# A change to a kernel

A Trainium2 kernel in Tile for eight cores. Each change is traced through the code before it is run; then its result is given, and at the end why.

## The reference

~~~python
import jax, jax.numpy as jnp
from jax import lax
import numpy as np
D_MODEL = 1024
BATCH = 1
SEQ = 1024
DEPTH = 2
N_MIXERS = 2
RMS_EPS = 1e-6
LN_EPS = 1e-5
GMLP_EXPAND = 2
GMLP_WIDTH = GMLP_EXPAND * D_MODEL
GMLP_CHUNK = 128
GMLP_GROUPS = 8
GMLP_GROUP_WIDTH = GMLP_WIDTH // GMLP_GROUPS
HEAD_DIM = 64
HEADS_PER_GROUP = D_MODEL // HEAD_DIM
DILATED_GROUPS = ((128, 1), (512, 4), (2048, 16))
N_DIL_GROUPS = len(DILATED_GROUPS)
ATTN_WIDTH = HEADS_PER_GROUP * HEAD_DIM
ATTN_BLOCK = 128
ROPE_THETA = 10000.0
N_A_LAYERS = (DEPTH + 1) // 2
N_B_LAYERS = DEPTH // 2
kernel_name = "hybrid_gmlp_dilated_attn_trunk"
def rms_norm(x, gain):
    xf = x.astype(jnp.float32)
    y = xf * lax.rsqrt(jnp.mean(xf * xf, axis=-1, keepdims=True) + RMS_EPS)
    return (y * gain.astype(jnp.float32)).astype(x.dtype)
def layer_norm(x, gain, bias):
    xf = x.astype(jnp.float32)
    mu = jnp.mean(xf, axis=-1, keepdims=True)
    var = jnp.mean(jnp.square(xf - mu), axis=-1, keepdims=True)
    y = (xf - mu) * lax.rsqrt(var + LN_EPS)
    return (y * gain.astype(jnp.float32) + bias.astype(jnp.float32)).astype(x.dtype)
def rope_tables(seq_len):
    inv_freq = 1.0 / (ROPE_THETA ** (jnp.arange(0, HEAD_DIM, 2, dtype=jnp.float32) / HEAD_DIM))
    ang = jnp.arange(seq_len, dtype=jnp.float32)[:, None] * inv_freq[None, :]
    return jnp.cos(ang), jnp.sin(ang)
def apply_rope(t, cos, sin):
    tf = t.astype(jnp.float32)
    t1, t2 = tf[..., : HEAD_DIM // 2], tf[..., HEAD_DIM // 2:]
    c = cos[None, :, None, :]
    s = sin[None, :, None, :]
    return jnp.concatenate([t1 * c - t2 * s, t2 * c + t1 * s], axis=-1).astype(t.dtype)
def gmlp_mixer(h, w_in, ln_g, ln_b, w_s, b_s, w_out):
    B, S, _ = h.shape
    proj = h @ w_in
    uv = jax.nn.gelu(proj[..., : 2 * GMLP_WIDTH], approximate=False)
    z = proj[..., 2 * GMLP_WIDTH:]
    u, v = uv[..., :GMLP_WIDTH], uv[..., GMLP_WIDTH:]
    v = layer_norm(v, ln_g, ln_b)
    n_chunks = S // GMLP_CHUNK
    vc = v.reshape(B, n_chunks, GMLP_CHUNK, GMLP_GROUPS, GMLP_GROUP_WIDTH)
    causal = jnp.tril(jnp.ones((GMLP_CHUNK, GMLP_CHUNK), dtype=bool))
    w_masked = jnp.where(causal[None], w_s, jnp.zeros_like(w_s))
    sv = jnp.einsum('gts,bnsgc->bntgc', w_masked, vc) + jnp.transpose(b_s)[None, None, :, :, None]
    sv = sv.reshape(B, S, GMLP_WIDTH)
    y = u * sv * jax.nn.silu(z)
    return y @ w_out
def dilated_window_attention(q, k, v, window, dilation):
    B, S, H, Dh = q.shape
    steps = window // dilation
    L = S // dilation
    Lp = ((L + ATTN_BLOCK - 1) // ATTN_BLOCK) * ATTN_BLOCK
    N = Lp // ATTN_BLOCK
    def to_blocks(t):
        t = t.reshape(B, L, dilation, H, Dh).transpose(0, 2, 1, 3, 4)
        t = jnp.pad(t, ((0, 0), (0, 0), (0, Lp - L), (0, 0), (0, 0)))
        return t.reshape(B, dilation, N, ATTN_BLOCK, H, Dh)
    qb, kb, vb = to_blocks(q), to_blocks(k), to_blocks(v)
    pad_prev = ((0, 0), (0, 0), (1, 0), (0, 0), (0, 0), (0, 0))
    kk = jnp.concatenate([jnp.pad(kb, pad_prev)[:, :, :-1], kb], axis=3)
    vv = jnp.concatenate([jnp.pad(vb, pad_prev)[:, :, :-1], vb], axis=3)
    scale = 1.0 / np.sqrt(HEAD_DIM)
    scores = jnp.einsum('brnihk,brnjhk->brnhij', qb.astype(jnp.float32), kk.astype(jnp.float32)) * scale
    i_idx = jnp.arange(ATTN_BLOCK)[:, None]
    j_idx = jnp.arange(2 * ATTN_BLOCK)[None, :]
    n_idx = jnp.arange(N)[:, None, None]
    rel = ATTN_BLOCK + i_idx - j_idx
    valid = (rel >= 0) & (rel <= steps)
    valid = valid[None] & ((n_idx - 1) * ATTN_BLOCK + j_idx[None] >= 0)
    scores = jnp.where(valid[None, None, :, None], scores, -jnp.inf)
    lse = jax.nn.logsumexp(scores, axis=-1)
    p = jnp.exp(scores - lse[..., None])
    o = jnp.einsum('brnhij,brnjhk->brnihk', p.astype(v.dtype), vv)
    o = o.reshape(B, dilation, Lp, H, Dh)[:, :, :L]
    o = o.transpose(0, 2, 1, 3, 4).reshape(B, S, H, Dh)
    lse = lse.transpose(0, 1, 2, 4, 3).reshape(B, dilation, Lp, H)[:, :, :L]
    lse = lse.transpose(0, 2, 1, 3).reshape(B, S, H)
    return o, lse
def dilated_attention_mixer(h, w_in, w_out, cos, sin):
    B, S, _ = h.shape
    proj = h @ w_in
    qkv_width = N_DIL_GROUPS * 3 * ATTN_WIDTH
    qkv = proj[..., :qkv_width].reshape(B, S, N_DIL_GROUPS, 3, HEADS_PER_GROUP, HEAD_DIM)
    z = proj[..., qkv_width:]
    outs, lses = [], []
    for g, (window, dilation) in enumerate(DILATED_GROUPS):
        q = apply_rope(qkv[:, :, g, 0], cos, sin)
        k = apply_rope(qkv[:, :, g, 1], cos, sin)
        o, lse = dilated_window_attention(q, k, qkv[:, :, g, 2], window, dilation)
        outs.append(o)
        lses.append(lse)
    alpha = jax.nn.softmax(jnp.stack(lses, axis=0), axis=0)
    o = jnp.einsum('gbsh,gbshk->bshk', alpha, jnp.stack(outs, axis=0).astype(jnp.float32))
    y = o.astype(h.dtype).reshape(B, S, ATTN_WIDTH) * jax.nn.silu(z)
    return y @ w_out
def setup_float32(seed: int = 0) -> dict:
    key = jax.random.key(0)
    ks = jax.random.split(key, 12)
    D = D_MODEL
    x = jax.random.normal(ks[0], (BATCH, SEQ, D), jnp.float32)
    norm_pre = 1.0 + 0.05 * jax.random.normal(ks[1], (DEPTH, D), jnp.float32)
    norm_post = 1.0 + 0.05 * jax.random.normal(ks[2], (DEPTH, D), jnp.float32)
    a_w_in = jax.random.normal(ks[3], (N_A_LAYERS, D, 3 * GMLP_WIDTH), jnp.float32) * D ** -0.5
    a_ln_g = 1.0 + 0.05 * jax.random.normal(ks[4], (N_A_LAYERS, GMLP_WIDTH), jnp.float32)
    a_ln_b = 0.02 * jax.random.normal(ks[5], (N_A_LAYERS, GMLP_WIDTH), jnp.float32)
    a_w_s = jax.random.normal(ks[6], (N_A_LAYERS, GMLP_GROUPS, GMLP_CHUNK, GMLP_CHUNK), jnp.float32) * GMLP_CHUNK ** -0.5
    a_b_s = 1.0 + 0.1 * jax.random.normal(ks[7], (N_A_LAYERS, GMLP_GROUPS, GMLP_CHUNK), jnp.float32)
    a_w_out = jax.random.normal(ks[8], (N_A_LAYERS, GMLP_WIDTH, D), jnp.float32) * GMLP_WIDTH ** -0.5
    b_w_in = jax.random.normal(ks[9], (N_B_LAYERS, D, N_DIL_GROUPS * 3 * ATTN_WIDTH + ATTN_WIDTH), jnp.float32) * D ** -0.5
    b_w_out = jax.random.normal(ks[10], (N_B_LAYERS, ATTN_WIDTH, D), jnp.float32) * ATTN_WIDTH ** -0.5
    return {"x": x, "norm_pre": norm_pre, "norm_post": norm_post,
            "a_w_in": a_w_in, "a_ln_g": a_ln_g, "a_ln_b": a_ln_b, "a_w_s": a_w_s,
            "a_b_s": a_b_s, "a_w_out": a_w_out, "b_w_in": b_w_in, "b_w_out": b_w_out}
def reference_float32(x, norm_pre, norm_post, a_w_in, a_ln_g, a_ln_b, a_w_s, a_b_s, a_w_out, b_w_in, b_w_out):
    cos, sin = rope_tables(x.shape[1])
    for i in range(DEPTH):
        h = rms_norm(x, norm_pre[i])
        j = i // N_MIXERS
        if i % N_MIXERS == 0:
            y = gmlp_mixer(h, a_w_in[j], a_ln_g[j], a_ln_b[j], a_w_s[j], a_b_s[j], a_w_out[j])
        else:
            y = dilated_attention_mixer(h, b_w_in[j], b_w_out[j], cos, sin)
        x = x + rms_norm(y, norm_post[i])
    return x
_drawn_inputs = setup_float32
def setup_float32(seed=0):
    import zlib
    import numpy as np
    out = dict(_drawn_inputs(seed))
    spreads = {}
    factors = {'a_ln_b': 5.168}
    for name, (base, spread) in spreads.items():
        noise = np.random.default_rng([zlib.crc32(name.encode()), seed]).standard_normal(out[name].shape)
        drawn = base * np.exp(spread * noise) if base else spread * noise
        out[name] = __import__('jax').numpy.asarray(drawn.astype(out[name].dtype))
    for name, factor in factors.items():
        out[name] = (out[name] * factor).astype(out[name].dtype)
    return out
def setup_inputs():
    return {k: jnp.asarray(v).astype(jnp.bfloat16) for k, v in setup_float32(0).items()}
def reference(**inputs):
    out = reference_float32(**{k: v.astype(jnp.float32) for k, v in inputs.items()})
    return jax.tree.map(lambda v: v.astype(jnp.bfloat16), out)
~~~

## The kernel

This version passes the check below. Parts that the changes do not touch are left out, as marked.

~~~python
import numpy as np
import ml_dtypes
import concourse.bass as bass
from concourse import mybir
from concourse.replica_groups import get_cc_xor_peer_info
BF = mybir.dt.bfloat16
F32 = mybir.dt.float32
I32 = mybir.dt.int32
AF = mybir.ActivationFunctionType
OP = mybir.AluOpType
GROUPS = [list(range(8))]
D = 1024
S = 1024
BIG = 1e30
NEGINF = -3e38
LANES = 3
def input_shard_spec():
    m = ("core_a", "core_b", "hbm")
    return {
        "a_ln_g": (None, m),
        "a_ln_b": (None, m),
        "a_w_s": (None, m, None, None),
        "a_b_s": (None, m, None),
    }
def _tables():
# ... lines 26 to 28 left out
    cos = np.tile(np.cos(ang).T, (4, 1))
    sin = np.tile(np.sin(ang).T, (4, 1))
# ... lines 31 to 36 left out
    j = np.arange(128)[None, :]
    add = lambda ok: np.where(ok, 0.0, -BIG)
    cur, prev = j <= i, j >= i
    res = i % 4 == j % 4
    m01 = np.concatenate([add(prev), add(cur)], 1)
    m2 = np.concatenate([add(res), add(res & cur)], 1)
    big = np.concatenate([cos, sin, m01, m2], 1).astype(bf)
    to_dil = (np.arange(32)[None, :] == i // 4).astype(np.float32)
# ... lines 45 to 49 left out
def kernel(tc, ins, outs):
# ... lines 51 to 53 left out
    PE, ACT, DVE, POOL, SP = nc.tensor, nc.scalar, nc.vector, nc.gpsimd, nc.sync
# ... lines 55 to 59 left out
    with tc.sbuf_pool(name="per", bufs=1) as per, tc.sbuf_pool(name="rot2", bufs=2) as r2, tc.psum_pool(name="ps", bufs=1) as psp:
        def bank(shape=(128, 512), dt=F32, tag="ps", nm="bk"):
            return psp.tile(list(shape), dt, name=nm, tag=tag, bufs=6 if tag == "ps" else 2)
        idt = per.tile([128, 128], BF, name="idt")
        small = per.tile([128, small_np.shape[1]], BF, name="small")
        big = per.tile([128, big_np.shape[1]], BF, name="big")
        ptab = per.tile([128, pair_np.shape[1]], F32, name="ptab")
# ... lines 67 to 70 left out
        wout = per.tile([128, 16, D], BF, name="wout")
        bw = per.tile([128, 8, 10, 128], BF, name="bw")
        bwo = per.tile([128, 8, D], BF, name="bwo")
        mhalf = per.tile([128, 8], F32, name="mhalf")
        POOL.memset(mhalf[:], -0.5)
        ones = per.tile([128, 128], BF, name="ones")
        POOL.memset(ones[:], 1.0)
        POOL.affine_select(idt[:], ones[:], [[-1, 128]], OP.is_equal, 0.0, base=0, channel_multiplier=1)
        wide = per.tile([128, 512], BF, name="wide")
        POOL.memset(wide[:], 0.0)
        gP = per.tile([128, 512], BF, name="gP")
        gQ = per.tile([128, 512], BF, name="gQ")
        gF = per.tile([128, 512], BF, name="gF")
        gF4 = per.tile([128, 256], BF, name="gF4")
        x1q = [per.tile([128, 256], F32, name=f"x1q{q}") for q in range(2)]
        xo = [per.tile([128, 512], BF, name=f"xo{h}") for h in range(2)]
        xq = [per.tile([128, 512], BF, name=f"xq{h}") for h in range(2)]
        x1 = [per.tile([128, 512], F32, name=f"x1{h}") for h in range(2)]
        s4 = [per.tile([128, 4], F32, name=f"s4{h}") for h in range(2)]
        h2T = [per.tile([128, 8, 8, 64], BF, name="h2T0"), per.tile([128, 8, 2, 8, 32], BF, name="h2T1")]
        st = per.tile([128, 8, 6], F32, name="st")
        stall = [per.tile([128, 8, 4, 6], F32, name=f"stall{h}") for h in range(2)]
        yR = [per.tile([128, 8, 2, 64], BF, name=f"yR{h}") for h in range(2)]
        h2s = [per.tile([128, 2, 4, 64], BF, name=f"h2s{h}") for h in range(2)]
        def rsqrt(pool, a, n, nm):
            y = pool.tile([128, n], F32, name="rq" + nm)
            POOL.tensor_tensor(y[:], a[:], mhalf[:, 0:n], OP.pow)
            return y
        class Exchange:
            def __init__(self, *dsts, pieces=None):
                self.dst = dsts[0]
                self.cm = tc.collective(replica_groups=GROUPS, shared_outs=list(dsts), sems=pieces or len(dsts))
                self.cc = self.cm.__enter__()
            def send(self, d_ap, s_ap, **kw):
                inc = self.cc.remote_dma_broadcast_einops(d_ap, s_ap, remote_sem=self.cc.sems[0], **kw)
                self.cc.wait_inc(self.cc.sems[0], inc, acquire=[self.dst])
                self.cm.__exit__(None, None, None)
            def send_one(self, i, dst, d_ap, s_ap, **kw):
                inc = self.cc.remote_dma_broadcast_einops(d_ap, s_ap, remote_sem=self.cc.sems[i], **kw)
                self.cc.wait_inc(self.cc.sems[i], inc, acquire=[dst])
            def send_pieces(self, d_aps, s_aps, **kw):
                incs = [self.cc.remote_dma_broadcast_einops(d, s, remote_sem=sem, **kw) for d, s, sem in zip(d_aps, s_aps, self.cc.sems)]
                for d, inc, sem in zip(d_aps, incs, self.cc.sems):
                    self.cc.wait_inc(sem, inc, acquire=[d])
                self.cm.__exit__(None, None, None)
# ... lines 116 to 121 left out
        xn = pa.tile([128, 4, D], BF, name="xn")
        xs = pa.tile([64, D], BF, name="xs")
        hs = pa.tile([128, 8, 64], BF, name="hs")
        hT1 = pa.tile([128, 8, 8, 64], BF, name="hT1")
        yA = [pa.tile([128, 8, 2, 64], BF, name=f"yA{h}") for h in range(2)]
        wv = pa.tile([128, 8, 256], BF, name="wv")
        wu = pa.tile([128, 8, 256], BF, name="wu")
        wz = pa.tile([128, 8, 256], BF, name="wz")
        g0 = pa.tile([128, 8], BF, name="g0")
        g0f = pa.tile([128, 8], F32, name="g0f")
        win = ins["a_w_in"]
        loads = []
        def load(dst, src):
            return SP.dma_start(dst, src)
        def big_load(dst, src):
            i = load(dst, src)
            if len(loads) >= LANES:
                tc.add_manual_dep(i.ins, loads[-LANES].ins.name, mybir.DependencyInfo(mybir.DependencyClass.Sync, mybir.DependencyReason.DATA), reason="few loads in flight")
            loads.append(i)
        def loadx(c):
            load(xn[:, c, :], x[0, c * 128:(c + 1) * 128, :])
        def loadw(t, off, k0=0, k1=8):
            load(t[:, k0:k1], win[0, k0 * 128:k1 * 128, bass.ds(pid * 256 + off, 256)].rearrange("(k p) n -> p k n", p=128))
        wsn = pa.tile([128, 128], BF, name="wsn")
        lng = pa.tile([128, 2], BF, name="lng")
        lnb = pa.tile([128, 2], BF, name="lnb")
        bsB = pa.tile([128, 128], BF, name="bsB")
        def halves(n):
            return slice(n * 64, n * 64 + 64), slice(n * 512, n * 512 + 512)
        smalls = []
        smalls.append(lambda: load(ptab[:], paird[:, :]))
        for n in range(2):
            ps_, cs = halves(n)
            smalls.append(lambda ps_=ps_, cs=cs: load(xo[0][ps_, :], x[0, bass.ds(pid * 64, 64), cs]))
            smalls.append(lambda ps_=ps_, cs=cs: load(gQ[ps_, :], ins["norm_pre"][1:2, cs].partition_broadcast(64)))
            smalls.append(lambda ps_=ps_, cs=cs: load(gP[ps_, :], ins["norm_post"][0:1, cs].partition_broadcast(64)))
        for n in range(2):
            ps_, cs = halves(n)
            for q in range(2):
                smalls.append(lambda n=n, q=q, cs=cs: load(xo[1][n * 64 + q * 32:n * 64 + q * 32 + 32, :], x[0, bass.ds(pid * 32 + 512 + 256 * q, 32), cs]))
            smalls.append(lambda ps_=ps_, cs=cs: load(gF[ps_, :], ins["norm_post"][1:2, cs].partition_broadcast(64)))
        with nc.allow_non_contiguous_dma(reason="small per-channel vectors"):
            loadx(0)
# ... lines 165 to 184 left out
        JS = [0, 1, 3, 4, 6, 7, 2, 5, 8, 9]
# ... lines 186 to 202 left out
        hT0 = pa.tile([128, 8, 512], BF, name="hT0")
        def hT(h, k):
            return hT0[:, k, :] if h == 0 else hT1[:, k].rearrange("p r t -> p (r t)")
        vsb = pa.tile([128, 8, 256], BF, name="vsb")
        vh = pa.tile([128, 8, 256], BF, name="vh")
        def fold(t, ks, eng):
            for k in ks:
                if eng is ACT:
                    ACT.activation(t[:, k, :], t[:, k, :], AF.Copy, scale=g0f[:, k:k + 1])
                else:
                    DVE.tensor_scalar(t[:, k, :], t[:, k, :], g0f[:, k:k + 1], None, OP.mult)
        rs_of = {}
        def sq_x(c, eng):
            junk = pa2.tile([128, D], BF, name="junk")
            ss = pa2.tile([128, 1], F32, name="ss", bufs=4)
            rs = pa2.tile([128, 1], F32, name="rs", bufs=4)
            if eng is ACT:
                ACT.activation(junk[:], xn[:, c, :], AF.Square, accum_out=ss[:])
            else:
                sb = pa2.tile([128, 1], F32, name="sb")
                ACT.activation(junk[:, 0:512], xn[:, c, 0:512], AF.Square, accum_out=ss[:])
                DVE.scalar_tensor_tensor(junk[:, 512:1024], xn[:, c, 512:1024], 1.0, xn[:, c, 512:1024], OP.mult, OP.mult, accum_out=sb[:])
            POOL.tensor_scalar(rs[:], ss[:], 1e-6 * D, sb[:] if eng is None else 0.0, OP.add, OP.add)
            POOL.tensor_tensor(rs[:], rs[:], mhalf[:, 0:1], OP.pow)
            rs_of[c] = rs
        tps = {}
        def scale_x(c):
            DVE.tensor_scalar(xn[:, c, :], xn[:, c, :], rs_of[c][:], float(D) ** 0.5, OP.mult, OP.mult)
        def tr_x(c):
            tps[c] = bank((128, 8, 128), BF, nm="tp")
            for k in range(8):
                PE.transpose(tps[c][:, k, :], xn[:, c, k * 128:(k + 1) * 128], ident)
        def evac_x(c, eng):
            (DVE.tensor_copy if eng is DVE else ACT.copy)(hT0[:, :, c * 128:(c + 1) * 128], tps[c][:])
        def own_rs():
            junk = pa2.tile([128, D], BF, name="junk")
            ss = pa2.tile([64, 1], F32, name="sso")
            rs = pa2.tile([64, 1], F32, name="rso")
            ACT.activation(junk[0:64, :], xs[:], AF.Square, accum_out=ss[:])
            POOL.tensor_scalar(rs[:], ss[:], 1e-6 * D, None, OP.add)
            POOL.tensor_tensor(rs[:], rs[:], mhalf[0:64, 0:1], OP.pow)
            return rs
        def own_scale(rs):
            DVE.tensor_scalar(xs[:], xs[:], rs[:], float(D) ** 0.5, OP.mult, OP.mult)
        def own_tr():
            tp = bank((128, 8, 64), BF, nm="tpo")
            for k in range(8):
                PE.transpose(tp[:, k, :], xs[:, k * 128:(k + 1) * 128], ident[0:64, 0:64])
            DVE.tensor_copy(hs[:], tp[:])
        def vpart(c):
            vp = bank((128, 256))
            for k in range(8):
                PE.matmul(vp[:], hT(c // 4, k)[:, c % 4 * 128:c % 4 * 128 + 128], wv[:, k, :], start=(k == 0), stop=(k == 7))
            ACT.activation(vsb[:, c, :], vp[:], AF.Gelu)
        def bn(c):
            DVE.bn_stats(st[:, c, :], vsb[:, c, :])
        def stats_send(ex, h):
            (ex.send if h else lambda d, s, **kw: ex.send_one(0, stall[0][:], d, s, **kw))(stall[h][:].rearrange("p r c s -> p r (c s)"), st[:, 4 * h:4 * h + 4, :].rearrange("p c s -> p (c s)"), repeat="R p f -> S p R f")
        def proj_A(w, h, ct, mid=()):
            p = bank()
            for k in range(8):
                if k == 4:
                    for f in mid:
                        f()
                PE.matmul(p[:], w[:, k, ct * 128:(ct + 1) * 128], hT(h, k), start=(k == 0), stop=(k == 7))
            return p
        def zpart(h, ct, later=None):
            zp = proj_A(wz, h, ct)
            zt = pa2.tile([128, 512], BF, name="zt")
            ACT.activation(zt[:], zp[:], AF.Tanh, scale=0.5)
            zz = pa2.tile([128, 512], BF, name=f"zz{ct}")
            f = lambda: DVE.scalar_tensor_tensor(zz[:], zt[:], 1.0, zp[:], OP.add, OP.mult)
            f() if later is None else later.append(f)
            return zz
        vn = {}
        def vnorm_stats(h):
            mv = pa2.tile([128, 4, 2], F32, name="mv")
            for c in range(4):
                DVE.bn_aggr(mv[:, c, :], stall[h][:, :, c, :])
            ve = pa2.tile([128, 4], F32, name="ve")
            DVE.tensor_scalar(ve[:], mv[:, :, 1], 1e-5, None, OP.add)
            vn[h] = mv, rsqrt(pa2, ve, 4, "v")
        def vnorm(h):
            mv, rsv = vn[h]
            nmr = pa2.tile([128, 4], F32, name="nmr")
            def one(c):
                DVE.tensor_scalar(vh[:, 4 * h + c, :], vsb[:, 4 * h + c, :], rsv[:, c:c + 1], nmr[:, c:c + 1], OP.mult, OP.add)
            return [lambda: DVE.scalar_tensor_tensor(nmr[:], mv[:, :, 0], -1.0, rsv[:], OP.mult, OP.mult)] + [lambda c=c: one(c) for c in range(4)]
        def spatial(h, ct, zz):
            sp = bank((128, 4, 128), tag="oz", nm="sp")
            for c in range(4):
                PE.matmul(sp[:, c, :], vh[:, 4 * h + c, ct * 128:(ct + 1) * 128], wsT[:], start=True, stop=True)
            sv = pa2.tile([128, 4, 128], BF, name="sv")
            DVE.scalar_tensor_tensor(sv[:], sp[:], hg[:, ct:ct + 1], t2[:, ct:ct + 1, :].to_broadcast([128, 4, 128]), OP.mult, OP.add)
            svz = pa2.tile([128, 512], BF, name=f"svz{ct}")
            DVE.tensor_tensor(svz[:], sv[:].rearrange("p c t -> p (c t)"), zz[:], OP.mult)
            return svz
        ugs = {}
        def upart(h, ct, svz, mid=()):
            up = proj_A(wu, h, ct, mid)
            ug = pa2.tile([128, 512], BF, name="ug")
            ACT.activation(ug[:], up[:], AF.Gelu)
            ugs[h, ct] = ug
            if svz is not None:
                umul(h, ct, svz)
        def umul(h, ct, svz):
            ug = ugs[h, ct]
            if h == 0:
                DVE.tensor_tensor(yA[h][:, :, ct, :], ug[:].rearrange("p (s t) -> p s t", s=8), svz[:].rearrange("p (s t) -> p s t", s=8), OP.mult)
            else:
                a, b = (t[:].rearrange("p (q s t) -> p s q t", q=2, s=8) for t in (ug, svz))
                DVE.tensor_tensor(yA[h][:, :, ct, :].rearrange("p s (q t) -> p s q t", q=2), a, b, OP.mult)
        def out_proj(h, mid=()):
            y2 = bank(tag="oz", nm="y2")
            for kk in range(16):
                if kk == 5:
                    for f in mid:
                        f()
                for n in range(2):
                    PE.matmul(y2[n * 64:n * 64 + 64, :], yR[h][:, kk // 2, kk % 2, :], wout[:, kk, n * 512:(n + 1) * 512], start=(kk == 0), stop=(kk == 15))
            return y2
        sums = []
        def mid_norm(h, mid=(), fill=()):
            y2 = out_proj(h, mid)
            s3 = s4[h]
            yp = r2.tile([128, 512], BF, name="yp")
            DVE.tensor_tensor(yp[:], y2[:], gP[:], OP.mult)
            junkb = r2.tile([128, 512], BF, name="junk5")
            ACT.activation(junkb[:], yp[:], AF.Square, accum_out=s3[:, 2:3])
            junk = r2.tile([128, 512], BF, name="junk5")
            ACT.activation(junk[:], y2[:], AF.Square, accum_out=s3[:, 0:1])
            junkc = r2.tile([128, 512], BF, name="junk6")
            DVE.scalar_tensor_tensor(junkc[:], yp[:], 2.0, xo[h][:], OP.mult, OP.mult, accum_out=s3[:, 1:2])
            if h == 1:
                ex_h2[1] = Exchange(h2T[1][:], pieces=2)
            yield
            pp = bank((128, 4), tag="oz", nm="pp")
            PE.matmul(pp[:], pair, s3[:], start=True, stop=True)
            c3 = r2.tile([128, 4], F32, name="c3")
            a = r2.tile([128, 1], F32, name="a0")
            DVE.tensor_scalar(a[:], pp[:, 0:1], 1.0 / D, 1e-6, OP.mult, OP.add)
            DVE.tensor_scalar(c3[:], pp[:], 1.0 / D, None, OP.mult)
            sx = r2.tile([128, 1], F32, name="sx")
            DVE.tensor_scalar(sx[:], pp[:, 3:4], 1.0 / D, 1e-6, OP.mult, OP.add)
            rs = rsqrt(r2, a, 1, "m")
            yq = r2.tile([128, 512], BF, name="yq")
# ... lines 349 to 351 left out
            t = r2.tile([128, 1], F32, name="tm")
            DVE.tensor_scalar(t[:], c3[:, 2:3], rs[:], c3[:, 1:2], OP.mult, OP.add)
            v = r2.tile([128, 1], F32, name="vm")
            DVE.tensor_scalar(v[:], t[:], rs[:], sx[:], OP.mult, OP.add)
            rs2 = rsqrt(r2, v, 1, "n")
            for _ in range(2):
                fill and fill.pop(0)()
            r12 = r2.tile([128, 1], F32, name="r12")
            DVE.tensor_tensor(r12[:], rs[:], rs2[:], OP.mult)
            d1 = r2.tile([128, 128], BF, name="d1")
            d2 = r2.tile([128, 128], BF, name="d2")
            DVE.tensor_scalar(d2[:], ident, rs2[:], None, OP.mult)
            DVE.tensor_scalar(d1[:], ident, r12[:], None, OP.mult)
            while sums:
                sums.pop(0)()
            yield
            tph = bank((128, 4, 2, 64), tag="oz", nm="tph")
            for dj in range(4):
                PE.matmul(tph[:, dj, :, :].rearrange("p n t -> p (n t)"), xq[h][:, dj * 128:dj * 128 + 128], d2[:], start=True, stop=False)
                PE.matmul(tph[:, dj, :, :].rearrange("p n t -> p (n t)"), yq[:, dj * 128:dj * 128 + 128], d1[:], start=False, stop=True)
            ACT.copy(h2s[h][:].rearrange("p n d t -> p d n t"), tph[:])
            if h == 0:
# ... lines 374 to 376 left out
            while fill:
                fill.pop(0)()
            DVE.scalar_tensor_tensor(x1[h][:], yp[:], rs[:], xo[h][:], OP.mult, OP.add)
            if h == 1:
                for q in range(2):
                    for c in range(4):
                        r0 = c // 2 * 64 + q * 32
                        SP.dma_start(x1q[q][c * 32:c * 32 + 32, :], x1[1][r0:r0 + 32, c % 2 * 256:c % 2 * 256 + 256])
            yield
        def a2a(ex, h):
            ex.send(yR[h][:].rearrange("p r c t -> p r (c t)"), yA[h][:].rearrange("p r c t -> p r (c t)"), rearrange="R P S F -> S P R F")
        ex_h2 = {}
        wsm = pa.tile([128, 128], BF, name="wsm")
        wsT = pa.tile([128, 128], BF, name="wsT")
        hbs = pa.tile([128, 128], F32, name="hbs")
        hg = pa.tile([128, 2], F32, name="hg")
        hb = pa.tile([128, 2], F32, name="hb")
        t2 = pa.tile([128, 2, 128], F32, name="t2")
        def spatial_weight():
            wsTp = bank((128, 128), BF, nm="wsTp")
            PE.transpose(wsTp[:], wsm[:], ident)
            DVE.tensor_copy(wsT[:], wsTp[:])
            DVE.tensor_scalar(hbs[:], bsB[:], 0.5, None, OP.mult)
            DVE.tensor_scalar(hg[:], lng[:], 0.5, None, OP.mult)
            DVE.tensor_scalar(hb[:], lnb[:], 0.5, None, OP.mult)
        def spatial_bias():
            rsp = bank((128, 128))
            PE.matmul(rsp[:], ones[:], wsT[:], start=True, stop=True)
            for ct in range(2):
                DVE.scalar_tensor_tensor(t2[:, ct, :], rsp[:], hb[:, ct:ct + 1], hbs[:], OP.mult, OP.add)
        def own_tokens(h):
            DVE.tensor_tensor(xq[h][:], xo[h][:], gQ[:], OP.mult)
            junk = r2.tile([128, 512], BF, name="junk5")
            ACT.activation(junk[:], xo[h][:], AF.Square, accum_out=s4[h][:, 3:4])
        warm = pa.tile([128, 1], F32, name="warm")
# ... lines 412 to 414 left out
        for _ in range(8):
# ... lines 416 to 465 left out
        zf0.pop(0)()
        svs.append(spatial(0, 1, zz1))
        umul(0, 0, svs[0])
        upart(0, 1, svs[1])
# ... lines 470 to 488 left out
        z11 = zpart(1, 1, zf)
        fill.append(zf[1])
        upart(1, 0, None, [lambda: next(m0)])
        svs = [spatial(1, 0, z10), spatial(1, 1, z11)]
        umul(1, 0, svs[0])
# ... lines 494 to 498 left out
        with tc.sbuf_pool(name="pb", bufs=1, reuse_waits="tile") as pb, tc.sbuf_pool(name="pb2", bufs=2, reuse_waits="tile") as pb2:
            qk = {(g, w): pb.tile([128, S], BF, name=f"qk{g}{w}") for g in range(3) for w in range(2)}
            V0 = pb.tile([128, 8, 128], BF, name="V0")
            V12 = pb.tile([128, 8, 2, 128], BF, name="V12")
            zzb = [pb.tile([128, 512], BF, name=f"zzb{h}") for h in range(2)]
            yB = [pb.tile([128, 512], BF, name=f"yB{h}") for h in range(2)]
            yR2 = pb.tile([128, 8, 64], BF, name="yRb")
            yRq = pb.tile([128, 2, 8, 32], BF, name="yRq")
            xf = wout[:, 0:4, :].rearrange("p a (b f) -> p (a b) f", b=2)
            xfq = wout[:, 4:8, :].rearrange("p a (b f) -> p (a b) f", b=4).rearrange("p (q r) f -> p q r f", q=2)
            def hk(h, k):
                return h2T[h][:, k].rearrange("p r t -> p (r t)") if h == 0 else h2T[h][:, k].rearrange("p q r t -> p (q r t)")
            def perm(ap):
                return ap.rearrange("p (i r) -> p r i", r=4)
            roped = {}
            def P(hf, g, w, *mid):
# ... lines 515 to 520 left out
                raw = pb2.tile([128, 512], BF, name="raw")
# ... lines 522 to 524 left out
                ra = pb2.tile([128, 512], BF, name="ra")
                rb = pb2.tile([128, 512], BF, name="rb")
# ... lines 527 to 533 left out
            def R(hf, g, w, defer=False):
                ra, rb = roped[hf, g, w]
                rp = bank()
                PE.matmul(rp[:], rot, rb[:], start=True, stop=True)
                def add():
                    if g == 0:
                        DVE.tensor_tensor(qk[g, w][:, hf * 512:hf * 512 + 512], rp[:], ra[:], OP.add)
                    else:
                        dv = qk[g, w][:].rearrange("p (r n i) -> p r n i", r=4, n=2)[:, :, hf, :]
                        DVE.tensor_tensor(dv, perm(rp[:]), perm(ra[:]), OP.add)
                sums.append(add) if defer else add()
            def qblocks(hf, g):
                if g == 0:
                    return [(b - 4 * hf, b, b > 0) for b in range(4 * hf, 4 * hf + 4)]
                return [(r, 2 * r + hf, hf == 1) for r in range(4)]
            def scores(hf, g, e, mx, zs, split):
# ... lines 550 to 559 left out
                nm = pb2.tile([128, 2, 2], F32, name="nm", bufs=3)
                def maxima(i):
                    li, qb, hp = blks[i]
                    nn = 256 if hp else 128
                    for h in range(2):
                        sc[h, li] = pb2.tile([128, 256], F32, name="sc", bufs=8)
                        DVE.tensor_tensor_reduce(sc[h, li][:, 0:nn], tl[h][:, i * 256:i * 256 + nn], mk[:, 256 - nn:256], 1.0, NEGINF, OP.add, OP.max, accum_out=mx[:, h * 4 + li:h * 4 + li + 1])
                def negate(i, n):
                    DVE.tensor_scalar(nm[:, :, i:i + n], mx.rearrange("p (h b) -> p h b", h=2)[:, :, e + i:e + i + n], -0.125, None, OP.mult)
                def rest():
                    maxima(1)
                    negate(1, 1)
                maxima(0)
                if split:
                    negate(0, 1)
                    rests.append(rest)
                else:
                    if hf == 1:
# ... lines 578 to 580 left out
                def one(h, li, nn):
                    pt = pb2.tile([128, 256], BF, name="pt", bufs=26) if nn == 256 else pb2.tile([128, 128], BF, name="ps", bufs=18)
                    ACT.activation(pt[:, 0:nn], sc[h, li][:, 0:nn], AF.Exp, bias=nm[:, h, li - e:li - e + 1], scale=0.125, accum_out=zs[:, h * 4 + li:h * 4 + li + 1])
                    pts[hf, g, h, li] = pt
                for li, qb, hp in blks:
                    for h in range(2):
                        pend.append(lambda h=h, li=li, nn=256 if hp else 128: one(h, li, nn))
            pend = []
            rests = []
            def exps(n=4):
                while pend and n:
                    pend.pop(0)()
                    n -= 1
            pts = {}
            def to_dilated(S0, MZ):
                ex_ = pb2.tile([128, 4, 4, 4], F32, name="exd")
                DVE.tensor_tensor(ex_[:], S0[:].rearrange("p (c b) -> p b c", b=4).unsqueeze(3).to_broadcast([128, 4, 4, 4]),
                                  is_res.unsqueeze(1).unsqueeze(1).to_broadcast([128, 4, 4, 4]), OP.mult)
                def move():
                    bm = bank((128, 16), nm="bm")
                    for b in range(4):
                        PE.matmul(bm[32 * b:32 * b + 32, :], to_dil, ex_[:, b, :, :].rearrange("p c r -> p (c r)"), start=True, stop=True, tile_position=(0, 32 * b))
                    DVE.tensor_copy(MZ[:, :, 0, :], bm[:].rearrange("p (s x) -> p s x", s=2))
                return move
            def weights(MZ, n=2):
                M = pb2.tile([128, 8], F32, name="Mj")
                DVE.tensor_reduce(M[:], MZ[:, 0, :, :].rearrange("p g x -> p x g"), mybir.AxisListType.X, OP.max)
                d = pb2.tile([128, 3, 8], F32, name="dj")
                DVE.tensor_tensor(d[:], MZ[:, 0, :, :], M[:].unsqueeze(1).to_broadcast([128, 3, 8]), OP.subtract)
                e = pb2.tile([128, 3, 8], F32, name="ej")
                exps(n)
                ACT.activation(e[:], d[:], AF.Exp, scale=0.125)
                exps()
                yield
                w = pb2.tile([128, 3, 8], F32, name="wj")
                DVE.tensor_tensor(w[:], e[:], MZ[:, 1, :, :], OP.mult)
                zt = pb2.tile([128, 8], F32, name="zj")
                DVE.tensor_reduce(zt[:], w[:].rearrange("p g x -> p x g"), mybir.AxisListType.X, OP.add)
                DVE.reciprocal(zt[:], zt[:])
                a = pb2.tile([128, 3, 8], F32, name="aj")
                DVE.scalar_tensor_tensor(a[:], e[:], 0.5, zt[:].unsqueeze(1).to_broadcast([128, 3, 8]), OP.mult, OP.mult)
                yield a
            def to_tokens(a):
                ex_ = pb2.tile([128, 4, 4, 2], BF, name="ext")
                DVE.tensor_tensor(ex_[:], a[:, 0, :].rearrange("p (h r) -> p r h", h=2).unsqueeze(2).to_broadcast([128, 4, 4, 2]),
                                  is_blk.unsqueeze(1).unsqueeze(3).to_broadcast([128, 4, 4, 2]), OP.mult)
                def move():
                    bm = bank((128, 8), nm="bm")
                    for r in range(4):
                        PE.matmul(bm[:], to_tok[:, 3 - r:131 - r], ex_[:, r, :, :].rearrange("p b h -> p (b h)"), start=(r == 0), stop=(r == 3))
                    a0 = pb2.tile([128, 4, 2], F32, name="a0t")
                    DVE.tensor_copy(a0[:].rearrange("p b h -> p (b h)"), bm[:])
                    return a0
                return move
            def diagonals(hf, g, ag, engs=(DVE,), lis=range(4)):
                dg = {}
                for li in lis:
                    for h in range(2):
                        dg[li, h] = pb2.tile([128, 128], BF, name="dg", bufs=24)
                        eng = engs[(li * 2 + h) % len(engs)]
                        if eng is ACT:
                            ACT.activation(dg[li, h][:], ident, AF.Copy, scale=ag(h, li))
                        else:
                            eng.tensor_scalar(dg[li, h][:], ident, ag(h, li), None, OP.mult)
                return dg
            def weighted_banks(hf, g, dg, q=None):
                units = [(li, qb, kb, 128 * (hp and kb == qb)) for li, qb, hp in qblocks(hf, g) for kb in ((qb - 1, qb) if hp else (qb,)) if q is None or g or li // 2 == q]
                nu, cs = (2, slice(0, 128)) if q is None or g == 0 else (4, slice(q * 64, q * 64 + 64))
                for u0 in range(0, len(units), nu):
                    us = units[u0:u0 + nu]
                    tp = bank((128, nu, 2, 256 // nu), nm="tw")
                    for u, (li, qb, kb, off) in enumerate(us):
                        for h in range(2):
                            PE.matmul(tp[:, u, h, :], pts[hf, g, h, li][:, off:off + 128], dg[li, h][:, cs], start=True, stop=True, skip_group_check=True)
                    n = len(us)
                    pw = pb2.tile([128, 512], BF, name="pw", bufs=12)
                    pw = pw[:].rearrange("p (u h n) -> p u h n", u=nu, h=2)
                    turn[0] += 1
                    (ACT.copy if turn[0] % 3 else DVE.tensor_copy)(pw[:, 0:n], tp[:, 0:n])
                    yield g, pw, us
            turn = [0]
            def add_values(O, bk, started, q=None):
                g, pw, us = bk
                for u, (li, qb, kb, off) in enumerate(us):
                    for h in range(2):
# ... lines 666 to 674 left out
                        PE.matmul(dst, lv, p, start=h not in started, stop=True, skip_group_check=True)
                        started.add(h)
            def v0proj(hf, *mid):
                vp = bank((128, 512))
                for b in range(4):
                    if b == 3 - hf:
                        for f in mid:
                            f()
                    for k in range(8):
                        PE.matmul(vp[:, b * 128:b * 128 + 128], hk(hf, k)[:, b * 128:b * 128 + 128], bw[:, k, 6, :], start=(k == 0 and b == 0), stop=(k == 7), skip_group_check=True)
                return lambda eng: eng(V0[:, 4 * hf:4 * hf + 4, :].rearrange("p b n -> p (b n)"), vp[:])
            def v12proj(hf, r0, *mid):
                vp = bank((128, 2, 256))
                for e in range(2):
                    if e:
                        for f in mid:
                            f()
                    for k in range(8):
                        PE.matmul(vp[:, e, :], hk(hf, k)[:, r0 + e::4], bw[:, k, 7:9, :].rearrange("p j n -> p (j n)"), start=(k == 0 and e == 0), stop=(k == 7), skip_group_check=True)
                vdst = V12[:].rearrange("p (r n) g k -> p r n (g k)", n=2)[:, r0:r0 + 2, hf, :]
                return lambda eng: eng(vdst, vp[:])
            def zproj(hf):
                p = bank(nm="zb")
                for k in range(8):
                    PE.matmul(p[:], bw[:, k, 9, :], hk(hf, k), start=(k == 0), stop=(k == 7))
                zt = pb2.tile([128, 512], BF, name="ztb", bufs=1)
                yield
                ACT.activation(zt[:], p[:], AF.Tanh, scale=0.5)
                yield
                DVE.scalar_tensor_tensor(zzb[hf][:], zt[:], 1.0, p[:], OP.add, OP.mult)
                yield
            def gather0(cc, q, src):
                for arm in tc.SwitchCoreId([mybir.EngineType.Pool], n=128):
                    r = arm.logical % 8
                    to = get_cc_xor_peer_info(arm.logical, r)
                    cc.remote_dma(xfq[:, q, r, :], src[:], remote_sem=cc.sems[2 + q], pid=to.peer_pid, routing_id=to.peer_routing_id, dma_engine_mask=to.peer_dma_mask)
                    if r == 0:
                        inc = sum(get_cc_xor_peer_info(arm.logical + p, p).peer_dma_mask.bit_count() for p in range(8))
                        cc.wait_inc(cc.sems[2 + q], inc, acquire=[xfq[:, q]])
                ov = out[0].rearrange("(h r t) f -> h t r f", h=4, t=32)
                for c in range(4):
                    (SP, ACT)[c % 2 * q].dma_start(ov[2 + q][:, :, c * 256:c * 256 + 256], xfq[c * 32:c * 32 + 32, q])
            none = lambda: None
            def finish_quarter(q):
                o2 = bank((128, 256), tag="oz", nm="o2q")
                for k in range(8):
                    for c in range(4):
                        PE.matmul(o2[c * 32:c * 32 + 32, :], yRq[:, q, k, :], bwo[:, k, c * 256:c * 256 + 256], start=(k == 0), stop=(k == 7), tile_position=(0, 32 * c))
                yield
                ss = pb2.tile([128, 1], F32, name="ssq")
                junk = pb2.tile([128, 256], BF, name="junkq", bufs=1)
                ACT.activation(junk[:], o2[:], AF.Square, accum_out=ss[:])
                og = pb2.tile([128, 256], F32, name="ogq")
                DVE.tensor_tensor(og[:], o2[:], gF4[:], OP.mult)
                yield
                pp = bank((128, 4), nm="ppq")
                PE.matmul(pp[:, 0:1], quad, ss[:], start=True, stop=True)
                a = pb2.tile([128, 1], F32, name="aq")
                DVE.tensor_scalar(a[:], pp[:, 0:1], 1.0 / D, 1e-6, OP.mult, OP.add)
                rs = rsqrt(pb2, a, 1, "q")
                yield
                x2 = pb2.tile([128, 256], BF, name="x2q")
                DVE.scalar_tensor_tensor(x2[:], og[:], rs[:], x1q[q][:], OP.mult, OP.add)
                yield x2
            def finish(hf, mid=(), fill=()):
                o2 = bank(tag="oz", nm="o2")
                for k in range(8):
                    if k == 6:
                        for f in mid:
                            f()
                    for n in range(2):
                        PE.matmul(o2[n * 64:n * 64 + 64, :], yR2[:, k, :], bwo[:, k, n * 512:(n + 1) * 512], start=(k == 0), stop=(k == 7))
                ss = pb2.tile([128, 1], F32, name="ssb")
                junk = pb2.tile([128, 512], BF, name="junkb", bufs=1)
                ACT.activation(junk[:], o2[:], AF.Square, accum_out=ss[:])
                ex = Exchange(xf)
                yield
                pp = bank((128, 4), tag="oz", nm="ppb")
                PE.matmul(pp[:, 0:1], pair, ss[:], start=True, stop=True)
                a = pb2.tile([128, 1], F32, name="ab")
                DVE.tensor_scalar(a[:], pp[:, 0:1], 1.0 / D, 1e-6, OP.mult, OP.add)
                og = pb2.tile([128, 512], F32, name="og", bufs=1)
                DVE.tensor_tensor(og[:], o2[:], gF[:], OP.mult)
                rs = rsqrt(pb2, a, 1, "b")
                for f in fill:
                    f()
                yield
                x2 = pb2.tile([128, 512], BF, name="x2", bufs=1)
                POOL.tensor_scalar(og[:], og[:], rs[:], None, OP.mult)
                POOL.tensor_tensor(x2[:], og[:], x1[hf][:], OP.add)
                ex.send(xf, x2[:], repeat="R p f -> S p R f")
                ov = out[0].rearrange("(h r t) f -> h t r f", h=2, t=64)
                for n in range(2):
                    SP.dma_start(ov[0][:, :, n * 512:(n + 1) * 512], xf[n * 64:n * 64 + 64, :, :])
                yield
            def front(hf, t1, t2, t3, t4):
                S0 = pb2.tile([128, 16], F32, name="S0")
                MZ = pb2.tile([128, 2, 3, 8], F32, name="MZ")
                def Sc(g, e, split=False):
                    mx, zs = (S0[:, 0:8], S0[:, 8:16]) if g == 0 else (MZ[:, 0, g, :], MZ[:, 1, g, :])
                    return lambda: scores(hf, g, e, mx, zs, split)
                def Ro(g, w, defer=False):
                    return lambda: R(hf, g, w, defer)
                moves = []
                def dil():
                    moves.append(to_dilated(S0, MZ))
                def undil():
                    moves[0]()
                P(hf, 0, 0)
                t1()
                P(hf, 0, 1, Ro(0, 0))
                t2()
                P(hf, 1, 0, Ro(0, 1))
                t3()
                P(hf, 1, 1, Ro(1, 0), Sc(0, 0, True))
                t4()
                if hf == 0:
                    side = mid_norm(1, [exps, Ro(1, 1), Sc(0, 2)], [Sc(1, 2), lambda: None, lambda: P(hf, 2, 1, Ro(2, 0, True))])
                    next(side)
                    P(hf, 2, 0, Sc(1, 0, True))
                    next(side)
                    v0proj(hf, Ro(2, 1), dil)(ACT.copy)
                    exps()
                    next(side)
                    v12proj(hf, 0, Sc(2, 0))(DVE.tensor_copy)
                    Sc(2, 2)()
                    exps()
                    undil()
                    w = weights(MZ)
                    next(w)
                else:
                    P(hf, 2, 0, Ro(1, 1), Sc(0, 2, True))
                    P(hf, 2, 1, Ro(2, 0), Sc(1, 0, True))
                    side = finish(0, [exps, Ro(2, 1), Sc(1, 2), dil])
                    next(side)
                    exps()
                    v0proj(hf, lambda: next(side), Sc(2, 0))(ACT.copy)
                    exps()
                    next(side)
                    v12 = v12proj(hf, 0, Sc(2, 2), undil)
                    w = weights(MZ, 4)
                    next(w)
                    v12(DVE.tensor_copy)
                z = zproj(hf)
                next(z)
                next(z)
                def ag(g):
                    return lambda h, li: a[:, g, h * 4 + li:h * 4 + li + 1]
                if hf == 0:
                    v12 = v12proj(hf, 2)
                    a = next(w)
                    move0 = to_tokens(a)
                    d1 = diagonals(hf, 1, ag(1))
                    d2 = diagonals(hf, 2, ag(2), (POOL,) * 6 + (DVE,) * 2)
                    return move0, d1, d2, [lambda: v12(ACT.copy), lambda: next(z)]
                a = next(w)
                move0 = to_tokens(a)
                d1 = diagonals(hf, 1, ag(1), lis=(0, 1))
                a0 = []
                v12 = v12proj(hf, 2, lambda: a0.append(move0()))
                d1.update(diagonals(hf, 1, ag(1), lis=(2, 3)))
                d2 = diagonals(hf, 2, ag(2), (POOL, ACT) * 3 + (DVE,) * 2)
                return a0[0], d1, d2, lambda: v12(ACT.copy), lambda: next(z)
            def tail(hf, move0, d1, d2, late):
                O = bank(tag="oz", nm="O")
                started = set()
                bks = []
                def run(g, dg):
                    for bk in weighted_banks(hf, g, dg):
                        bks.append(bk)
                        if len(bks) > 3 and len(bks) % 2 == 0:
                            for b in bks[-4:-2]:
                                add_values(O, b, started)
                        yield
                turn[0] = 0
                yield from run(1, d1)
                for f in late:
                    f()
                a0 = move0()
                d0 = diagonals(hf, 0, lambda h, li: a0[:, li, h:h + 1])
                yield from run(2, d2)
                yield from run(0, d0)
                ex = Exchange(yR2[:])
                for bk in bks[-2:]:
                    add_values(O, bk, started)
                DVE.tensor_tensor(yB[hf][:], O[:], zzb[hf][:], OP.mult)
                ex.send(yR2[:], yB[hf][:].rearrange("p (s t) -> p s t", s=8), rearrange="R P S F -> S P R F")
            def tail_quarters(a0, d1, d2, copy_v12, gate):
                def diag0(*lis):
                    return diagonals(1, 0, lambda h, li: a0[:, li, h:h + 1], (DVE, POOL), lis)
                d0 = diag0(0, 1)
                copy_v12()
                ex = Exchange(yRq[:], xfq, pieces=4)
                cc = ex.cc
                O, started, bks = {}, {}, []
                def add(i):
                    q, bk = bks[i]
                    if q not in O:
                        O[q], started[q] = bank(tag="oz", nm="Oq"), set()
                    add_values(O[q], bk, started[q], q)
                    if i % 6 == 5:
                        c = slice(q * 256, q * 256 + 256)
                        DVE.tensor_tensor(yB[1][:, c], O[q][:, 0:256], zzb[1][:, c], OP.mult)
                        inc = cc.remote_dma_broadcast_einops(yRq[:, q], yB[1][:, c].rearrange("p (s t) -> p s t", s=8), remote_sem=cc.sems[q], rearrange="R P S F -> S P R F")
                        cc.wait_inc(cc.sems[q], inc, acquire=[yRq[:, q]])
                turn[0] = 0
                for q in range(2):
                    for g, dg in ((1, d1), (2, d2), (0, d0)):
                        for bk in weighted_banks(1, g, dg, q):
                            bks.append((q, bk))
                            if len(bks) == 3:
                                gate()
                                d0.update(diag0(2, 3))
                            if len(bks) > 3:
                                add(len(bks) - 4)
                for i in range(9, 12):
                    add(i)
                ms = ms_cm
                for q in range(2):
                    f = finish_quarter(q)
                    next(f)
                    if q == 0:
                        scratch = bank(nm="scratch")
                        for _ in range(2):
                            PE.matmul(scratch[:], ones[:], wide[:], start=True, stop=True)
                    next(f)
                    next(f)
                    x2 = next(f)
                    ms.__exit__(None, None, None)
                    gather0(cc, q, x2)
                    if q == 0:
                        ms = tc.manual_schedule(engines={mybir.EngineType.PE, mybir.EngineType.Activation, mybir.EngineType.DVE, mybir.EngineType.Pool})
                        ms.__enter__()
                ex.cm.__exit__(None, None, None)
            tl0 = tail(0, *front(0, none, lambda: own_tokens(1), none, none))
            def some(n):
                return lambda: [next(tl0, None) for _ in range(n)]
            tail_quarters(*front(1, some(3), some(3), some(3), some(4)))
~~~

## The check

Each version is built for the chip and then run in the instruction-level simulator with its race detector on. The run must end, and the outputs must be finite and agree with the reference within bounds. A version can fail by a data race, a semaphore race, a deadlock, NaN or inf, wrong values, a read of memory that it has not written, or a refusal by the build. The simulator fills memory that was never written with NaN and refuses most reads of bytes that still belong to an earlier tile. Tile gives a tile its slot at its first write; tiles of one tag take their slots in the order in which the code first writes them, while other ready work may be reordered; a deadlock over slots is found when the kernel is built.

## Change 1, to the kernel above

~~~diff
--- before.py
+++ after.py
@@ -829,10 +829,9 @@
                     return move0, d1, d2, [lambda: v12(ACT.copy), lambda: next(z)]
                 a = next(w)
                 move0 = to_tokens(a)
-                d1 = diagonals(hf, 1, ag(1), lis=(0, 1))
-                a0 = []
-                v12 = v12proj(hf, 2, lambda: a0.append(move0()))
-                d1.update(diagonals(hf, 1, ag(1), lis=(2, 3)))
+                d1 = diagonals(hf, 1, ag(1))
+                v12 = v12proj(hf, 2)
+                a0 = [move0()]
                 d2 = diagonals(hf, 2, ag(2), (POOL, ACT) * 3 + (DVE,) * 2)
                 return a0[0], d1, d2, lambda: v12(ACT.copy), lambda: next(z)
             def tail(hf, move0, d1, d2, late):
@@ -878,17 +877,26 @@
                         inc = cc.remote_dma_broadcast_einops(yRq[:, q], yB[1][:, c].rearrange("p (s t) -> p s t", s=8), remote_sem=cc.sems[q], rearrange="R P S F -> S P R F")
                         cc.wait_inc(cc.sems[q], inc, acquire=[yRq[:, q]])
                 turn[0] = 0
-                for q in range(2):
+                def banks(q):
                     for g, dg in ((1, d1), (2, d2), (0, d0)):
-                        for bk in weighted_banks(1, g, dg, q):
-                            bks.append((q, bk))
-                            if len(bks) == 3:
-                                gate()
-                                d0.update(diag0(2, 3))
-                            if len(bks) > 3:
-                                add(len(bks) - 4)
-                for i in range(9, 12):
-                    add(i)
+                        yield from weighted_banks(1, g, dg, q)
+                gens = [banks(q) for q in range(2)]
+                def transposes(q):
+                    for _, bk in zip(range(3), gens[q]):
+                        bks.append((q, bk))
+                def adds(i):
+                    for j in range(i, i + 3):
+                        add(j)
+                transposes(0)
+                gate()
+                d0.update(diag0(2, 3))
+                transposes(0)
+                adds(0)
+                transposes(1)
+                adds(3)
+                transposes(1)
+                adds(6)
+                adds(9)
                 ms = ms_cm
                 for q in range(2):
                     f = finish_quarter(q)
~~~

### Trace

1. Hunks in order.
 - Hunk 1 (`front`, `hf == 1`): the two calls that fill `d1` become one `diagonals(hf, 1, ag(1))`. `v12proj(hf, 2)` loses its mid callback, and `a0 = [move0()]` now follows all its matmuls. Touched: tags "dg" (24 slots), "ps" PSUM (`vp`, `bm`; 6 banks) and "a0t".
 - Hunk 2 (`tail_quarters`): the loop with lag `add(len(bks) - 4)` becomes generators `banks(q)`, `transposes(q)` pulling three banks, and `adds(i)` doing three adds. Touched: "ps" banks `tw`, tag "pw" (12 slots), tag "oz" (`O[0]`, `O[1]`), `yB[1]`, `yRq`, `cc.sems[0]` and `cc.sems[1]`, and list `bks`.

2. Hunk 1, the keys and slots of `d1`. The default `lis=range(4)` gives keys (0,0) to (3,1), eight tiles, the same keys as the two calls. `engs=(DVE,)` leaves the engine unchanged. First-write order in "dg" is d1 ×8, d2 ×8, `diag0(0, 1)` ×4, `diag0(2, 3)` ×4, which is 24. The earlier order was identical. Those tiles replace the 24 of `hf == 0` (8 + 8 + 8). Are the old ones released first? `tail(0)` yields 2 (g=1: 4 units, nu=2) + 2 + 4 (g=0: 1+2+2+2 = 7 units) = 8 times, so the ninth `next` finishes it. The callbacks give 3+3+3+4 = 13, and the ninth falls inside `t3()`, before any `diagonals` of `hf == 1`. Closed: all readers of the old tiles precede the new writes in the code.

3. Hunk 1, `move0` after `v12proj`. In `v12proj`, `if e: for f in mid: f()` runs an empty loop with no mid. `vp` is first written at e=0, k=0 in both versions, and `bm` after it, so the "ps" order `vp`, `bm` stays. Previously `bm` was written between the e=0 and e=1 matmuls, in another bank; now it follows e=1. The accumulation of `vp` uses `start=(k == 0 and e == 0)`: one clear for the bank, and e=1 writes columns 256 to 511, whose bits are clear, so it overwrites. The Trainium skill's PSUM page states that use of one `first_mm` for two groups with disjoint columns.

4. Could in-order engines now wait on one another around `bm`? PE order: `vp` e=0, `vp` e=1, `bm`. DVE order: `ext` in `to_tokens`, eight d1 diagonals, then the copy out of `bm`. The d1 diagonals need `a` from `weights` and `ident` only, nothing from `bm`. `bm` needs `ext`, which DVE issues earlier, and a "ps" slot. Long-lived "ps" tiles there are `zb` (held until `gate`) and `vp` (held until `copy_v12`), two of six. There is no backward edge. The value `a0[0]` is the tile returned by `move`, read first by `diag0(0, 1)`, after its copy. The hidden head of `weights` input is not at issue, since `a = next(w)` is unmoved.

5. Hunk 2, how many banks does each generator yield? `hf` is 1. g=1: four blocks with `hp` true give 8 units, nu=4, 2 banks. g=2: likewise 2. g=0: `li // 2 == q` keeps two blocks, 4 units, nu=2, 2 banks. That is 6 per quarter and 12 in all.
 `zip(range(3), gens[q])` pulls from `range` first; on the fourth round `range` ends before the generator is asked, so no bank is lost. The first `transposes(0)` takes g1, g1, g2; the second takes g2, g0, g0. The same holds for q=1. `bks` is then 0-5 for q=0 and 6-11 for q=1, as before.

6. Are all banks present when an add asks for one?
 - `adds(0)`: 0-2, with 6 banks present.
 - `transposes(1)`: now 9 present; `adds(3)`: 3-5.
 - `transposes(1)`: now 12; `adds(6)`: 6-8; `adds(9)`: 9-11.
 No index is out of range or repeated. `add(5)` and `add(11)` satisfy `i % 6 == 5`. In the old loop `add(5)` ran when `len(bks)` was 9; now also after nine banks.

7. Does each diagonal exist on use? `banks(0)` reaches g=0 in the second `transposes(0)` with li 0 and 1, from `d0 = diag0(0, 1)`. `banks(1)` reaches g=0 in the second `transposes(1)` with li 2 and 3, from `d0.update(diag0(2, 3))` after bank 3. The tuple holds the same dict object, so the update is seen. `d1` and `d2` are complete.
 `gate()` is the third `next(z)`, which writes `zzb[1]`; its first reader is the multiply in `add(5)`. `copy_v12()` precedes every `add`. Thus the values read are written before.

8. "pw" slots. A tile is written by the evacuation in `weighted_banks` and released after its `add_values` matmuls. Unadded tiles: 6 after two `transposes(0)`, 3 after `adds(0)`, 6, 3, then 6 before `adds(6)`. The peak is 6 of 12; the eight tiles of the first tail were all consumed inside `tail`. The old lag peaked at 4. Could a transposition wait for a later add? That would need more than 12 unadded tiles, which never occurs.

9. "ps" banks for `tw`. Each `weighted_banks` trip emits the copy `(ACT.copy if turn[0] % 3 else DVE.tensor_copy)` before `yield`, so six back-to-back trips reuse banks whose readers are already in the code. Bank one is copied by ACT, two by ACT, three by DVE, then the pattern repeats; `turn[0] = 0` is still set before. With `zb` alive until `gate`, the first three trips need at most four banks. A tile shape of (128, 4, 2, 64) or (128, 2, 2, 128) F32 is 2048 bytes, one bank.

10. `O` and its bits. Lines of `add_values` are left out, so `dst` and `lv` are unseen; the visible matmul uses `start=h not in started`. Within each quarter the adds run in the same order 0-5 and 6-11. The only matmuls placed differently between them write `tw` tiles, which live in other banks, since two live tiles do not share one. So no bit of `O[q]` is cleared mid-sum by the new order. "oz" has two slots: `O[0]` starts in `add(0)`, `O[1]` in `add(6)`, and `o2q` follows once `O[0]` has been read by the multiply of `add(5)`. Same sequence as before.

11. Sends. `add(5)` reads `yB[1][:, 0:256]` and uses `cc.sems[0]`; `add(11)` reads columns 256-511 and uses `cc.sems[1]`. Each occurs once, with its own `wait_inc` and `acquire=[yRq[:, q]]`, unchanged and in the same order. `yB[1]` columns are disjoint, so the second multiply does not overwrite bytes in flight. `gather0` keeps sems 2 and 3.

12. Manual schedule. `ms_cm` is made in lines left out; whatever engines it fixes, every dependency found above runs from earlier to later code, so a fixed code order stays executable. Names: `banks` does not shadow `bank`; `q` in `add` is local; the later `for q in range(2)` sets its own. No new operand or engine pairing arises.

13. Weighing. No fault was found. The riskiest change is six transposed banks outstanding before the first add; `bufs=12` on "pw" and the copy emitted before `yield` close it. Next is the `zip` pull, closed by `range` standing first. Sums keep their order, so values should be unchanged. The forecast is a pass.

Verdict before the run: it passes the check (chance of passing: 93 in 100).

### Result

The version passed the check.

## Why change 1 passed

A near version gave wrong values:

~~~text
AssertionError: relative error 3.391710e-01 > 2e-2
assert 0.33917097569079546 < 0.02
~~~

From that version to this one:

~~~diff
--- before.py
+++ after.py
@@ -878,7 +878,10 @@
                         cc.wait_inc(cc.sems[q], inc, acquire=[yRq[:, q]])
                 turn[0] = 0
-                gens = [(q, gen) for q in range(2) for gen in [(bk for g, dg in ((1, d1), (2, d2), (0, d0)) for bk in weighted_banks(1, g, dg, q))]]
+                def banks(q):
+                    for g, dg in ((1, d1), (2, d2), (0, d0)):
+                        yield from weighted_banks(1, g, dg, q)
+                gens = [banks(q) for q in range(2)]
                 def transposes(q):
-                    for _, bk in zip(range(3), gens[q][1]):
+                    for _, bk in zip(range(3), gens[q]):
                         bks.append((q, bk))
                 def adds(i):
~~~

The two quarters are now made first and drawn later, three banks at a time, so each generator must keep its own `q`. `weighted_banks` uses it twice: for group 0, `li // 2 == q` picks the blocks, and for groups 1 and 2, `slice(q * 64, q * 64 + 64)` picks the diagonal's columns. In this version `q` is a parameter of `def banks(q)`, and `gens = [banks(q) for q in range(2)]` passes 0 and 1 at the call, so each generator has its own.

The near version's inner generator expression called `weighted_banks(1, g, dg, q)` only when drawn. Its `q` was the variable of the surrounding list comprehension, which stood at 1 by then. So `gens[0]` also produced quarter 1's banks, while `bks.append((q, bk))` labelled them 0. No key was missing, because `d0.update(diag0(2, 3))` precedes the second `transposes(0)`. Both quarters yield six banks, so no count or wait went wrong. The values were finite and wrong: `3.391710e-01 > 2e-2`. The rule is Python's late binding of closures, read from the code; the message gives only the error's size.

The deeper batching is closed by the peak of six unadded "pw" tiles against `bufs=12`.

The trace in hindsight. The forecast was right. Steps 5 to 8 decided it: six banks per quarter, twelve in all, every add behind its bank, at most six of twelve "pw" slots unadded; all recount correctly. The gap is the near version's risk: step 5 writes "The same holds for q=1" and step 12 checks the `q` of `add`, but neither asks when the `q` of each generator is fixed. Step 10 rested on the left-out lines of `add_values`, and step 12 on the left-out `ms_cm`; the pass settles both for the simulator. The chip was not run.

To carry over. When a loop is turned into generators that are drawn later, check for each one when its loop variable is bound: a function parameter is fixed at the call, while a variable read through a closure has the value it holds when it is read, which after the loop is its last.
